# A change to a kernel

A Trainium2 kernel in Tile. Each change is traced through the code before it is run; then its result is given, and at the end why.

## The inputs

From the reference program:

~~~python
D_MODEL = 1024
BATCH = 1
SEQ = 2048
DEPTH = 1
DEC_BATCH = 8
DEC_SEQ = 4
PAST_LEN = 16384
PAGE_SIZE = 128
N_META = 16
D_MIX = D_MODEL
D_BRANCH = D_MIX // 4
SSD_HEAD_DIM = 64
SSD_HEADS = D_BRANCH // SSD_HEAD_DIM
SSD_STATE = 64
SSD_GROUPS = 2
SSD_CONV = 4
SSD_CHUNK = 128
SSD_XBC = D_BRANCH + 2 * SSD_GROUPS * SSD_STATE
S5_GROUP = 16
S5_GROUPS = D_BRANCH // S5_GROUP
S5_STATE = 64
GDN_HEAD_DIM = 64
GDN_HEADS = D_BRANCH // GDN_HEAD_DIM
GDN_CONV = 4
GDN_CHUNK = 64
GDN_QKV = 3 * D_BRANCH
HG_HEAD_DIM = 64
HG_HEADS = D_BRANCH // HG_HEAD_DIM
HG_CHUNK = 64
_IN_SIZES = (D_BRANCH, SSD_XBC, SSD_HEADS,
             D_BRANCH, D_BRANCH,
             D_BRANCH, GDN_QKV, GDN_HEADS, GDN_HEADS,
             D_BRANCH, D_BRANCH, D_BRANCH, D_BRANCH)
D_IN = 8 * D_BRANCH + SSD_XBC + GDN_QKV + SSD_HEADS + 2 * GDN_HEADS
DN_ALPHA = (2 * DEPTH) ** 0.25
DN_BETA = (8 * DEPTH) ** -0.25
LN_EPS = 1e-5
RMS_EPS = 1e-6
L2_EPS = 1e-6
_first_inputs = setup_inputs
~~~

The reference program's inputs, by name, type and shape:

~~~text
x_prompt: float32 [1, 2048, 1024]
x_sample: float32 [8, 4, 1024]
state_ssd: float32 [1, 8, 4, 64, 64]
state_ssd_conv: float32 [1, 8, 3, 512]
state_s5_re: float32 [1, 8, 16, 64]
state_s5_im: float32 [1, 8, 16, 64]
state_gdn: float32 [1, 8, 4, 64, 64]
state_gdn_conv: float32 [1, 8, 3, 768]
state_hgrn: float32 [1, 8, 4, 64, 64]
meta_tokens: float32 [16, 1024]
ln_in_g: float32 [1024]
ln_in_b: float32 [1024]
w_in: float32 [1, 1024, 3340]
ssd_conv_w: float32 [1, 4, 512]
ssd_conv_b: float32 [1, 512]
ssd_dt_bias: float32 [1, 4]
ssd_a_log: float32 [1, 4]
ssd_d: float32 [1, 4]
ssd_norm_g: float32 [1, 4, 64]
s5_lam_re: float32 [1, 16, 64]
s5_lam_im: float32 [1, 16, 64]
s5_log_dt: float32 [1, 16]
s5_b_re: float32 [1, 16, 64, 16]
s5_b_im: float32 [1, 16, 64, 16]
s5_c_re: float32 [1, 16, 16, 64]
s5_c_im: float32 [1, 16, 16, 64]
s5_d: float32 [1, 16, 16]
s5_glu_w: float32 [1, 256, 256]
s5_glu_b: float32 [1, 256]
gdn_conv_w: float32 [1, 4, 768]
gdn_conv_b: float32 [1, 768]
gdn_a_log: float32 [1, 4]
gdn_dt_bias: float32 [1, 4]
gdn_norm_g: float32 [1, 4, 64]
hg_lb_raw: float32 [1, 256]
hg_norm_g: float32 [1, 4, 64]
w_out: float32 [1, 1024, 1024]
ln_g: float32 [1, 1024]
ln_b: float32 [1, 1024]
~~~

## The kernel

This version passes the check below. Parts that the changes do not touch are left out, as marked.

~~~python
import math
from contextlib import ExitStack
import concourse.bass as bass
import concourse.tile as tile
from concourse import mybir
from concourse.masks import make_identity
import concourse._compat as _compat
def _quiet(msg, *args, **kwargs):
    kwargs.pop("level", None)
_compat.warn_once_per_call_stack = _quiet
_compat.log.warn_once_per_call_stack = _quiet
try:
# ... lines 13 to 21 left out
PSUM = bass.MemoryType.PSUM
DRAM = bass.MemoryType.DRAM
MUL, ADD, SUB = ALU.mult, ALU.add, ALU.subtract
DM = 1024
SEQ = 2048
META = 16
DB = 8
DS = 4
TP = SEQ + META
NS = DB * DS
TT = TP + NS
NT = 17
NSEG = DB + 1
LN_EPS = 1e-5
# ... lines 36 to 42 stand in the diff
    0, 256, 768, 772, 1028, 1284, 1540, 2308, 2312, 2316, 2572, 2828, 3084)
def tw(t):
    return 128 if t < 16 else 48
def dap(ap, off, dims):
    return bass.AP(tensor=ap.tensor, offset=ap.offset + off, ap=[list(d) for d in dims])
class Kern:
    def __init__(self, tc, a, o):
        self.tc, self.nc, self.a, self.o = tc, tc.nc, a, o
        nc = tc.nc
# ... lines 52 to 57 stand in the diff
    def mm(self, out, lhsT, rhs, start=True, stop=True, **kw):
        self.PE.matmul(out, lhsT, rhs, start=start, stop=stop, **kw)
    def consts(self, cp, ps):
        nc, V, S, G = self.nc, self.V, self.S, self.G
# ... lines 62 to 67 left out
        G.affine_select(out=self.triu, in_=self.ones, compare_op=ALU.is_ge, fill=0.0,
                        base=0, pattern=[[1, 128]], channel_multiplier=-1)
        self.negm = cp.tile([128, 128], F32, name="negm")
        V.tensor_scalar(self.negm, self.triu, -1.0, 1e30, op0=ADD, op1=MUL)
        self.hsel = cp.tile([128, 2], F32, name="hsel")
# ... lines 73 to 79 left out
        G.affine_select(out=e9, in_=e9, compare_op=ALU.is_ge, fill=0.0,
                        base=-12, pattern=[[1, 48]], channel_multiplier=-4)
        G.affine_select(out=e9, in_=e9, compare_op=ALU.is_ge, fill=0.0,
                        base=15, pattern=[[-1, 48]], channel_multiplier=4)
        V.memset(e9[0:1, 0:16], 1.0)
        p = ps.tile([128, 512], F32, name="px")
# ... lines 86 to 88 left out
        p = ps.tile([128, 512], F32, name="px")
# ... lines 90 to 97 left out
        a, V = self.a, self.V
# ... lines 99 to 121 left out
        p = ps.tile([128, 512], F32, name="px")
# ... lines 123 to 126 left out
        self.cw = {}
# ... lines 128 to 148 left out
        p = ps.tile([128, 512], F32, name="px")
# ... lines 150 to 160 left out
    def ln_stats(self, pool, xt, n):
        V = self.V
        st = pool.tile([128, 2, 6], F32, name="lnst")
# ... lines 164 to 169 left out
        rs = pool.tile([128, 1], F32, name="lnrs")
        self.G.tensor_tensor(rs[:n], ve[:n], self.mhalf[:n, 0:1], ALU.pow)
        return mv, rs
    def load_norm_x(self, xp, sp, t, grow, brow):
        V, G = self.V, self.G
        n = tw(t)
        xt = xp.tile([128, DM], F32, name="xt")
        for r0, k, src in self.x_rows(t):
            self.ld(xt[r0:r0 + k], src)
        mv, rs = self.ln_stats(sp, xt, n)
        V.tensor_scalar(xt[:n], xt[:n], mv[:n, 0:1], rs[:n, 0:1], op0=SUB, op1=MUL)
        G.tensor_tensor(xt[:n], xt[:n], grow[:n], MUL)
# ... lines 182 to 198 stand in the diff
            for kk in range(4):
                raw = wp.tile([128, 2, 524], F32, name="wtr", bufs=2)
                for c0, src, n in ((0, C_UB, 256), (256, C_ID, 256), (512, C_DT, 4), (516, C_A, 4), (520, C_B, 4)):
                    self.ld(raw[:, :, c0:c0 + n],
                            w_in[0, 256 * kk:256 * kk + 256, src:src + n].rearrange("(k p) c -> p k c", p=128))
                S.copy(wth[:, 2 * kk:2 * kk + 2], raw)
                V.tensor_tensor(wtl[:, 2 * kk:2 * kk + 2], raw, wth[:, 2 * kk:2 * kk + 2].bitcast(F32), SUB)
            xh, xl = self.xh, self.xl
            for t in range(NT):
                n = tw(t)
                t0 = 128 * t
                xt = self.load_norm_x(xp, sp, t, grow, brow)
                self.st(self.xn_d[t0:t0 + n], xt[:n])
                for hf in range(2):
                    p = ps.tile([128, 512], F32, name="px")
                    pv = p.rearrange("p (k c) -> p k c", k=4)
# ... lines 215 to 220 left out
                pu = pj.tile([128, 512], F32, name="pj")
                pi = pj.tile([128, 512], F32, name="pj")
# ... lines 223 to 235 left out
    def gates(self, cp, sp, ps):
        V, S = self.V, self.S
        W = 12
        def T(w=8, name=None, pool=None):
# ... lines 240 to 246 left out
        S.activation(e, ab, AF.Exp, scale=-1.0)
# ... lines 248 to 258 left out
        V.scalar_tensor_tensor(p, p, 1.0, z, op0=ADD, op1=MUL)
        V.tensor_scalar(p, p, 2.0, None, op0=MUL)
# ... lines 261 to 270 left out
        b1 = T(4, "g_b1")
# ... lines 272 to 276 left out
        pa = ps.tile([128, 512], F32, name="px")
# ... lines 278 to 303 left out
        pc = ps.tile([128, 512], F32, name="px")
# ... lines 305 to 310 left out
        for i, (t0, k) in enumerate(((0, 8), (8, 8), (16, 1))):
            pt = ps.tile([128, 512], F32, name="px")
            self.tr(pt[:16 * k, 0:128], rw[:, t0:t0 + k, :].rearrange("p t c -> p (t c)"))
            rs = sp.tile([128, 128], F32, name="g_rs", bufs=2)
            V.tensor_copy(rs[:16 * k], pt[:16 * k, 0:128])
            self.st(self.rows_d[t0:t0 + k].rearrange("t c i -> (t c) i"), rs[:16 * k])
    def proj(self, c0):
        V, S, a = self.V, self.S, self.a
        raw = self.wp.tile([128, 8, 128], F32, name="wraw", bufs=1)
        self.ld(raw, a["w_in"][0, :, c0:c0 + 128].rearrange("(k p) c -> p k c", p=128))
        wh = self.wp.tile([128, 8, 128], F32R, name="wh")
        S.copy(wh, raw)
        wl = self.wp.tile([128, 8, 128], F32R, name="wl")
        V.tensor_tensor(wl, raw, wh.bitcast(F32), SUB)
        for nb, (t0, n) in enumerate(BLK):
            p = self.pj.tile([128, 512], F32, name="pj")
            i = 0
            for k in range(8):
                for w, x in ((wh, self.xh), (wh, self.xl), (wl, self.xh)):
# ... lines 330 to 368 stand in the diff
        V.tensor_scalar(r[:48, 16], pv[:48, 16], L2_EPS, None, op0=ADD)
        rf = r.rearrange("p t h -> p (t h)")
        G.tensor_tensor(rf, rf, self.mhalf[:, 0:2 * NT], ALU.pow)
        if scale != 1.0:
# ... lines 373 to 385 stand in the diff
        n = tw(t)
        d = pool.tile([128, nh, 128], F32, name=tag)
        self.ld(d[:n, :, :n], dap(self.rows_d, (t * 16 + rows0) * 128, [[0, n], [128, nh], [1, n]]))
        m = self.negm if t < 16 else self.negm_t
        G.tensor_tensor(d[:n, :, :n], d[:n, :, :n], m[:n, None, :n].to_broadcast([n, nh, n]), ADD)
        for h in range(nh):
            S.activation(d[:n, h, :n], d[:n, h, :n], AF.Exp, bias=self.nac[:n, t, rows0 + h:rows0 + h + 1])
        return d
    def c_pre(self, p, k, q):
        V = self.V
        for t in range(NT):
            n = tw(t)
            t0 = 128 * t
            dec = self.decay(self.fp, "cdec", t, 4 + 2 * p, 2)
            pks = []
            ma = self.fp.tile([128, 2, 2, 128], F32, name="cma")
            for h in range(2):
                pk = self.pk.tile([128, 2, 256], F32, name="pk")
# ... lines 404 to 413 left out
    def base_inv(self):
        V, G = self.V, self.G
        for bt in range(3):
            nchunk = 8 if bt < 2 else 1
            npar = 16 * nchunk if bt < 2 else 8
            big = self.rp.tile([128, BIG], F32, name="raw")
            D = big[:, 0:1024].rearrange("p (j i) -> p j i", j=32)
            T = big[:, 1024:2048].rearrange("p (i c) -> p i c", i=32)
            if bt < 2:
                for c in range(8):
                    for h in range(4):
                        self.ld(D[16 * c + 4 * h:16 * c + 4 * h + 4],
                                dap(self.ma_d[8 * bt + c], h * 128, [[32 * 1024 + 32, 4], [1024, 32], [1, 32]]))
            else:
                G.memset(big[:8, 0:1024], 0.0)
                for h in range(4):
                    self.ld(D[2 * h:2 * h + 1], dap(self.ma_d[16], h * 128, [[0, 1], [1024, 32], [1, 32]]))
                    self.ld(D[2 * h + 1:2 * h + 2, 0:16, 0:16],
                            dap(self.ma_d[16], h * 128 + 32 * 1024 + 32, [[0, 1], [1024, 16], [1, 16]]))
            G.memset(big[:npar, 1024:2048], 0.0)
            G.memset(big[:npar, 1024:2048:33], 1.0)
            tmp = self.fp.tile([128, 256], F32, name="bit", bufs=1)
            for j in range(31):
                m = 31 - j
                tv = tmp[:npar, 0:m * (j + 1)].rearrange("p (i c) -> p i c", i=m)
# ... lines 439 to 445 stand in the diff
            else:
                for h in range(4):
                    for j in range(2):
                        self.st(self.tb_d[j, 16, h, 0:2], big[2 * h:2 * h + 2, 1024 * j:1024 * j + 1024])
# ... lines 450 to 456 stand in the diff
        V, S, G = self.V, self.S, self.G
        def fn(z, p):
            S.activation(z, p, AF.Silu)
            if br != "B":
                V.tensor_scalar(z, z, self.gn[br][:, j:j + 1], None, op0=MUL)
        self.stream_out(c0 + 128 * j, [(fn, self.z_d["ABCD".index(br) * 2 + j])])
# ... lines 463 to 484 stand in the diff
                self.stream_out(C_QD + 128 * j, [(lambda z, p: S.activation(z, p, AF.Silu), self.qfk_d[j])])
            for j in range(2):
# ... lines 487 to 490 left out
                def fk(z, p):
                    S.activation(z, p, AF.Sigmoid, scale=-1.0)
# ... lines 493 to 496 left out
            for j in range(2):
                self.z_tile("D", j, C_ZD)
            for g, (i0, ni, op, os_) in enumerate(((0, 4, 3, 10), (4, 6, 7, 14))):
# ... lines 500 to 506 stand in the diff
    def exp_acc(self, pool, dst, x):
        V = self.V
        sh = list(dst.shape)
# ... lines 510 to 515 left out
        V.tensor_scalar(n, n, MAGIC, None, op0=ADD)
# ... lines 517 to 519 left out
        V.tensor_scalar(dst, r, 1.0 / 5040.0, None, op0=MUL)
        for k in (720.0, 120.0, 24.0, 6.0, 2.0, 1.0):
            V.scalar_tensor_tensor(dst, dst, 1.0 / k, r, op0=ADD, op1=MUL)
        V.tensor_scalar(dst, dst, 1.0, None, op0=ADD)
        V.tensor_scalar(n, n, 127.0, 8388608.0, op0=ADD, op1=MUL)
        V.tensor_copy(i, n)
        V.tensor_tensor(dst, dst, i.bitcast(F32), MUL)
    def b_setup(self, bp, tp, ps):
        V, S, G, a = self.V, self.S, self.G, self.a
        TWO_PI = 2.0 * math.pi
        def P(name):
            return bp.tile([128, 16], F32, name=name)
# ... lines 532 to 535 left out
        p = ps.tile([128, 512], F32, name="pb")
# ... lines 537 to 551 left out
        V.tensor_scalar(k, k, MAGIC, None, op0=ADD)
        V.tensor_scalar(k, k, -MAGIC, None, op0=ADD)
        r = P("br")
        c1 = 6.28125
        c2 = 0.0019350051879882812
# ... lines 557 to 563 left out
        V.tensor_scalar(m, r2, math.pi, None, op0=ALU.is_gt)
# ... lines 565 to 602 left out
        b1 = tp.tile([128, 16, 16], F32, name="bs_b1")
        b2 = tp.tile([128, 16, 16], F32, name="bs_b2")
# ... lines 605 to 621 left out
        for dst, n1, n2 in ((Xc, "s5_c_re", "s5_c_im"), (Yc, "s5_c_im", "s5_c_re")):
# ... lines 623 to 625 left out
            p = ps.tile([128, 512], F32, name="pb")
# ... lines 627 to 632 left out
        tw9 = tp.tile([128, 16, 9, 16], F32, name="bs_w9")
# ... lines 634 to 640 left out
        self.W1 = bp.tile([128, 16, 128], F32, name="W1")
        for gq in range(4):
            wt = tp.tile([128, 4, 8, 16], F32, name="bs_wt")
            wu = tp.tile([128, 4, 8, 16], F32, name="bs_wu")
            for g in range(4):
                gg = 4 * gq + g
                s8 = [128, 8, 16]
                V.tensor_tensor(wt[:, g], X[:, gg:gg + 1, :].to_broadcast(s8), self.rev(pr, gg).to_broadcast(s8), MUL)
                V.tensor_tensor(wu[:, g], Y[:, gg:gg + 1, :].to_broadcast(s8), self.rev(pi, gg).to_broadcast(s8), MUL)
            V.tensor_tensor(wt, wt, wu, ADD)
            p = ps.tile([128, 512], F32, name="pb")
# ... lines 652 to 659 stand in the diff
        for gq in range(4):
            p = ps.tile([128, 512], F32, name="pb")
# ... lines 662 to 672 stand in the diff
        vr, vi = P("bvr"), P("bvi")
        for _ in range(3):
# ... lines 675 to 677 left out
        self.cosT = bp.tile([128, 16, 65], F32, name="cosT")
        self.sinT = bp.tile([128, 16, 65], F32, name="sinT")
# ... lines 680 to 703 left out
        for dst, src in ((self.l8i, pi[:, 8]), (self.l4i, pi[:, 4])):
            V.tensor_copy(dst, src)
            V.tensor_scalar(dst[0:64], dst[0:64], -1.0, None, op0=MUL)
        self.H0 = bp.tile([128, 16], F32, name="bH0")
        V.memset(self.H0, 0.0)
        self.gw = bp.tile([128, 2, 256], F32, name="gluw")
# ... lines 710 to 712 left out
    def swap(self, dst, src):
        self.st(dst[0:64], src[64:128])
# ... lines 715 to 757 stand in the diff
                gp = 4 * hq + g
                for k in range(2):
                    for gh in range(2):
                        gg = 8 * gh + gp
                        o = p[64 * gh:64 * gh + 64, 128 * g:128 * g + 128]
                        if k == 0:
                            self.mm(o, U[:, gp, gh, :], self.Tz[:, gg], start=True, stop=False)
                        else:
                            self.mm(o, H[:, gg, 0:64], self.Pw[:, gg, 1:9].rearrange("p d q -> p (d q)"),
# ... lines 767 to 773 stand in the diff
                self.tr(p[:, 128 * i:128 * i + 128], Yg[:, 4 * iq + i].rearrange("p g q -> p (g q)"))
            pv = p.rearrange("p (i h c) -> p i h c", i=4, h=2)
            for gh in range(2):
                V.tensor_copy(y5[:, gh, :, 4 * iq:4 * iq + 4].rearrange("p c i -> p i c"), pv[:, :, gh, :])
# ... lines 778 to 784 stand in the diff
            for k in range(2):
                self.mm(p[:, 0:n], self.gw[:, k, 128 * e:128 * e + 128], y5[:, k, 0:n], start=(k == 0), stop=(k == 1))
            sg = tp.tile([128, 512], F32, name="b_sg")
# ... lines 788 to 802 stand in the diff
            self.tr(p[:, 18 * g:18 * g + 18], ug[:, g].rearrange("p j q -> p (j q)"))
        U = tp.tile([128, 16, 18], F32, name="b_Ut")
        S.copy(U, p[:, 0:288].rearrange("p (g c) -> p g c", g=16))
        p = ps.tile([128, 512], F32, name="pb")
        for g in range(16):
            self.mm(p[:, 18 * g:18 * g + 18], self.W1[:, g, :], U[:, g, :])
        Vt = tp.tile([128, 16, 18], F32, name="b_Vt")
        S.copy(Vt, p[:, 0:288].rearrange("p (g c) -> p g c", g=16))
# ... lines 811 to 813 left out
        p = ps.tile([128, 512], F32, name="pb")
# ... lines 815 to 820 left out
        def step(dst, src, w, lr, li, v):
            sh = [128, w, 16]
            self.swap(hs[:, 0:w], src)
            V.tensor_tensor(dst, src, lr[:, None, :].to_broadcast(sh), MUL)
            V.tensor_tensor(tm[:, 0:w], hs[:, 0:w], li[:, None, :].to_broadcast(sh), MUL)
            V.tensor_tensor(dst, dst, tm[:, 0:w], ADD)
            V.tensor_tensor(dst, dst, v.rearrange("p g c -> p c g"), ADD)
        step(H[:, 1:2], H[:, 0:1], 1, self.l8r, self.l8i, Vt[:, :, 0:1])
        step(H[:, 10:11], H[:, 1:2], 1, self.l8r, self.l8i, Vt[:, :, 1:2])
        fs = tp.tile([128, 8, 16], F32, name="b_fs")
        step(fs, H[:, 2:10], 8, self.l4r, self.l4i, Vt[:, :, 10:18])
        p = ps.tile([128, 512], F32, name="pb")
# ... lines 833 to 835 left out
        V.tensor_copy(so[:16, 0], p[:16, 0:128])
        V.tensor_copy(so[:, 1], p[:, 128:256])
# ... lines 838 to 844 stand in the diff
                gg = 4 * gq + g
                o = p[:10, 128 * g:128 * g + 128]
                self.mm(o, U[:, gg, 0:10], self.Tz[:, gg], start=True, stop=False)
                self.mm(o, H[:, 0:10, gg], self.Pw[:, gg, 1:9].rearrange("p d q -> p (d q)"), start=False, stop=True)
            S.activation(Yg[:, :, 4 * gq:4 * gq + 4, :].rearrange("p i g q -> p g i q"),
                         p[:10].rearrange("p (g i q) -> p g i q", g=4, i=8), AF.Gelu_apprx_tanh)
        y5 = tp.tile([128, 2, 48], F32, name="b_y5t")
        p = ps.tile([128, 512], F32, name="pb")
        for i in range(8):
            for gh in range(2):
                q = 10 * (2 * i + gh)
                self.tr(p[:, q:q + 10], Yg[:, i, 8 * gh:8 * gh + 8, :].rearrange("p g q -> p (g q)"))
        pv = p[:, 0:160].rearrange("p (i h c) -> p i h c", i=8, h=2)
# ... lines 858 to 861 left out
    def ep_load(self, t):
        n = tw(t)
        ep = self.tp.tile([128, 4, 128], F32, name="ep")
        for h in range(2):
            self.ld(ep[64 * h:64 * h + 64, :, :n],
                    dap(self.rows_d, (t * 16 + 8 + h) * 128, [[0, 64], [256, 4], [1, n]]))
        return ep
    def a_chunk(self, t, ep, y6):
        V, S, G = self.V, self.S, self.G
        tp, n, t0 = self.tp, tw(t), 128 * t
# ... lines 872 to 874 left out
        L = self.decay(tp, "a_L", t, 0, 4)
        p = self.pa.tile([128, 512], F32, name="pa")
# ... lines 877 to 883 left out
        bt = tp.tile([128, 128], F32, name="a_bt")
        S.copy(bt[:n], p[:n, 256:384])
        scs = [self.pa.tile([128, 512], F32, name="pa") for _ in range(2)]
# ... lines 887 to 891 left out
        p = self.pa.tile([128, 512], F32, name="pa")
# ... lines 893 to 911 left out
            p = self.pa.tile([128, 512], F32, name="pa")
# ... lines 913 to 932 left out
                p = self.pa.tile([128, 512], F32, name="pa")
# ... lines 934 to 940 left out
    def c_chunk(self, t, ep, y6):
        V, S, G = self.V, self.S, self.G
        tp, n, t0 = self.tp, tw(t), 128 * t
# ... lines 944 to 957 left out
        if not tail:
# ... lines 959 to 962 left out
            v1 = [self.pc.tile([128, 4, 32], F32, name="pc") for _ in range(2)]
            v1s = tp.tile([128, 4, 32], F32, name="c_v1")
            for h in range(4):
                for b in range(2):
                    lo, hi = slice(64 * b, 64 * b + 32), slice(64 * b + 32, 64 * b + 64)
                    self.mm(v1[b][hi, h], MT[lo, h, hi], Tc[lo, h], tile_position=(64 * b, 64 * b + 32))
            for b in range(2):
                hi = slice(64 * b + 32, 64 * b + 64)
                S.copy(v1s[hi], v1[b][hi])
            x1 = [self.pc.tile([128, 4, 32], F32, name="pc") for _ in range(2)]
            for h in range(4):
                for b in range(2):
                    lo, hi = slice(64 * b, 64 * b + 32), slice(64 * b + 32, 64 * b + 64)
                    self.mm(x1[b][lo, h], v1s[hi, h], N[hi, h, hi], tile_position=(64 * b + 32, 64 * b))
            for b in range(2):
                lo, hi = slice(64 * b, 64 * b + 32), slice(64 * b + 32, 64 * b + 64)
                S.copy(N[lo, :, hi], x1[b][lo])
            p = self.pc.tile([128, 512], F32, name="pc")
# ... lines 981 to 985 left out
            p = self.pc.tile([128, 512], F32, name="pc")
# ... lines 987 to 991 left out
            p = self.pc.tile([128, 512], F32, name="pc")
# ... lines 993 to 1000 left out
        p = self.pc.tile([128, 512], F32, name="pc")
# ... lines 1002 to 1008 left out
        p = self.pc.tile([128, 512], F32, name="pc")
        rp = p[:, 0:256].rearrange("p (g d) -> p g d", g=2)
# ... lines 1011 to 1023 left out
        p = self.pc.tile([128, 512], F32, name="pc")
# ... lines 1025 to 1029 left out
        p = self.pc.tile([128, 512], F32, name="pc")
# ... lines 1031 to 1042 left out
            p2 = self.pc.tile([128, 512], F32, name="pc")
# ... lines 1044 to 1051 left out
            p = self.pc.tile([128, 512], F32, name="pc")
# ... lines 1053 to 1064 left out
    def tail_state(self, S9, kd, vflat, pool, tag, cdf):
        V, tp = self.V, self.tp
# ... lines 1067 to 1071 left out
        for g in range(2):
            for s3 in range(3):
# ... lines 1074 to 1079 left out
                pv = p[:, 0:384].rearrange("p (s d) -> p s d", s=3)
# ... lines 1081 to 1084 left out
    def d_group(self, t0c, nch, y6s):
        V, S, G = self.V, self.S, self.G
        tp = self.tp
# ... lines 1088 to 1090 left out
        t0 = 128 * t0c
# ... lines 1092 to 1105 left out
        p = self.pd.tile([128, 512], F32, name="pd")
        pv = p[:, 0:4 * nch].rearrange("p (c h) -> p c h", h=4)
# ... lines 1108 to 1120 left out
        while s < lim:
# ... lines 1122 to 1125 left out
            p = self.pd.tile([128, 512], F32, name="pd")
# ... lines 1127 to 1132 left out
            pa = p[:, 0:4 * nch * w].rearrange("p (a b r) -> p a b r", a=4 * nch, b=nb)
# ... lines 1134 to 1161 left out
            p = self.pd.tile([128, 512], F32, name="pd")
# ... lines 1163 to 1166 left out
            p = self.pd.tile([128, 512], F32, name="pd")
# ... lines 1168 to 1177 left out
                p = self.pd.tile([128, 512], F32, name="pd")
# ... lines 1179 to 1191 left out
                p2 = self.pd.tile([128, 512], F32, name="pd")
# ... lines 1193 to 1204 left out
    def final(self, t, y6):
        V, S, G, tp = self.V, self.S, self.G, self.tp
        n, t0 = tw(t), 128 * t
        sq = tp.tile([128, 6, 128], F32, name="f_sq")
        S.activation(sq[:, :, :n], y6[:, :, :n], AF.Square)
        p = self.pa.tile([128, 512], F32, name="pa")
        for i in range(6):
            self.mm(p[:n, 2 * i:2 * i + 2], sq[:, i, :n], self.hsel)
        r = tp.tile([128, 12], F32, name="f_r")
        if n < 128:
            V.memset(r, 1.0)
        V.tensor_scalar(r[:n], p[:n, 0:12], 1.0 / 64.0, RMS_EPS, op0=MUL, op1=ADD)
        G.tensor_tensor(r, r, self.mhalf[:, 0:12], ALU.pow)
        p = self.pa.tile([128, 512], F32, name="pa")
        self.tr(p[:12, 0:128], r)
        rs = tp.tile([12, 128], F32, name="f_rs")
        V.tensor_copy(rs, p[:12, 0:128])
        self.st(self.r_d[t], rs)
        R = tp.tile([128, 6, 128], F32, name="f_R")
        for h in range(2):
            self.ld(R[64 * h:64 * h + 64, :, :n], dap(self.r_d, t * 12 * 128 + h * 128, [[0, 64], [256, 6], [1, n]]))
        z = tp.tile([128, 6, 128], F32, name="f_z")
# ... lines 1227 to 1237 stand in the diff
        for half in range(2):
            h = op.tile([128, 8, 512], F32R, name=f"woh{half}")
            l = op.tile([128, 8, 512], F32R, name=f"wol{half}")
            for kk in range(4):
                raw = op.tile([128, 2, 512], F32, name="wor", bufs=1)
                self.ld(raw, a["w_out"][0, 256 * kk:256 * kk + 256, 512 * half:512 * half + 512]
                        .rearrange("(k p) c -> p k c", p=128))
                self.S.copy(h[:, 2 * kk:2 * kk + 2], raw)
                self.V.tensor_tensor(l[:, 2 * kk:2 * kk + 2], raw, h[:, 2 * kk:2 * kk + 2].bitcast(F32), SUB)
# ... lines 1247 to 1255 stand in the diff
        V.tensor_tensor(ml[:, :, :n], mx[:, :, :n], mh[:, :, :n].bitcast(F32), SUB)
        xt = self.xop.tile([128, DM], F32, name="xt")
        self.ld(xt[:n], self.xn_d[128 * t:128 * t + n])
        for half in range(2):
            wh, wl = self.wo[half]
            p = po.tile([128, 512], F32, name="po")
            i = 0
            for k in range(8):
                for l, w in ((mh, wh), (mh, wl), (ml, wh)):
                    self.mm(p[:n], l[:, k, :n], w[:, k, :], start=(i == 0), stop=(i == 23))
                    i += 1
            c = slice(512 * half, 512 * half + 512)
            V.scalar_tensor_tensor(xt[:n, c], xt[:n, c], ALPHA, p[:n], op0=MUL, op1=ADD)
        mv, rs = self.ln_stats(self.xop, xt, n)
        V.tensor_scalar(xt[:n], xt[:n], mv[:n, 0:1], rs[:n, 0:1], op0=SUB, op1=MUL)
        G.tensor_tensor(xt[:n], xt[:n], self.go[:n], MUL)
        G.tensor_tensor(xt[:n], xt[:n], self.bo[:n], ADD)
        yp, ys = self.o[0][0], self.o[1].rearrange("b s d -> (b s) d")
        if t == 0:
            self.st(yp[0:112], xt[16:128])
        elif t < 16:
            self.st(yp[128 * t - 16:128 * t + 112], xt)
        else:
            self.st(yp[2032:2048], xt[0:16])
            self.st(ys, xt[16:48])
    def chunk_setup(self, sp):
        V, G, a = self.V, self.G, self.a
# ... lines 1283 to 1304 left out
        V, G, a = self.V, self.G, self.a
# ... lines 1306 to 1327 left out
    def tail_store(self, br):
        o = self.o
        for g in range(2):
            for h in range(2):
# ... lines 1332 to 1336 left out
                self.st(o[op][0, 0, hd], src[:, 0])
                self.st(dap(o[os_], hd * 4096, [[64, 64], [16384, 8], [1, 64]]), src[:, 1:9])
    def run(self):
        tc, nc = self.tc, self.nc
        with ExitStack() as ctx:
            dr = ctx.enter_context(tc.tile_pool(name="dram", bufs=1, space=DRAM))
            cp = ctx.enter_context(tc.tile_pool(name="cp", bufs=1))
            self.u_d = dr.tile([TT, 256], F32, name="u_d")
            self.xn_d = dr.tile([TT, DM], F32, name="xn_d")
            self.v_d = dr.tile([TT, 256], F32, name="v_d")
            self.rows_d = dr.tile([NT, 16, 128], F32, name="rows_d")
            self.nrm_d = [dr.tile([NT, 2, 128], F32, name=f"nrm{i}") for i in range(4)]
            self.qkv_d = dr.tile([6, 128, TT], F32, name="qkv_d")
# ... lines 1350 to 1356 stand in the diff
            self.gat = cp.tile([128, NT, 12], F32, name="gat")
# ... lines 1358 to 1408 stand in the diff
                    self.tail_load(br)
                    if br == "C":
                        self.c_chunk(16, ep, y6)
                    elif br == "A":
                        self.a_chunk(16, ep, y6)
# ... lines 1414 to 1421 stand in the diff
        "s5_b_im", "s5_c_re", "s5_c_im", "s5_d", "s5_glu_w", "s5_glu_b", "gdn_conv_w", "gdn_conv_b", "gdn_a_log",
        "gdn_dt_bias", "gdn_norm_g", "hg_lb_raw", "hg_norm_g", "w_out", "ln_g", "ln_b"]
_OUTS = [((1, 2048, 1024), "float32"), ((8, 4, 1024), "float32"),
# ... lines 1425 to 1449 left out
~~~

## The check

Each version is built for the chip and then run in the instruction-level simulator with its race detector on. The run must end, and the outputs must be finite and agree with the reference within bounds. A version can fail by a data race, a semaphore race, a deadlock, NaN or inf, wrong values, a read of memory that it has not written, or a refusal by the build. The simulator fills memory that was never written with NaN and refuses most reads of bytes that still belong to an earlier tile. Tile gives a tile its slot at its first write; tiles of one tag take their slots in the order in which the code first writes them, while other ready work may be reordered; a deadlock over slots is found when the kernel is built.

## Change 1, to the kernel above

~~~diff
--- before.py
+++ after.py
@@ -36,7 +36,7 @@
 RMS_EPS = 1e-6
 L2_EPS = 1e-6
 ALPHA = 2.0 ** 0.25
-BLK = [(0, 420), (420, 420), (840, 420), (1260, 420), (1680, 416)]
+BLK = [(0, 512), (512, 512), (1024, 384), (1408, 384), (1792, 304)]
 RAWW = 3 + TP + 7 * DB
 BIG = 2176
 C_ZA, C_XBC, C_DT, C_ZB, C_UB, C_ZC, C_QKV, C_B, C_A, C_ZD, C_QD, C_FD, C_ID = (
@@ -52,6 +52,8 @@
         self.V, self.S, self.G, self.PE = nc.vector, nc.scalar, nc.gpsimd, nc.tensor
         self.ld = nc.sync.dma_start
         self.st = nc.sync.dma_start
+    def pool(self, name, bufs, **kw):
+        return self.tc.tile_pool(name=name, bufs=bufs, reuse_waits="tile", **kw)
     def tr(self, out, in_):
         n = in_.shape[0]
         self.PE.transpose(out, in_, self.ident[:n, :n])
@@ -182,17 +184,17 @@
         G.tensor_tensor(xt[:n], xt[:n], brow[:n], ADD)
         return xt
     def bcast_row(self, pool, src, name):
-        t = pool.tile([128, DM], F32, name=name)
+        t = pool.tile([128, DM], F32, name=name, bufs=1)
         self.ld(t, dap(src, 0, [[0, 128], [1, DM]]))
         return t
     def phase1a(self, sp, ps, pj):
         nc, V, S, G, a = self.nc, self.V, self.S, self.G, self.a
         with ExitStack() as ctx:
             tc = self.tc
-            wp = ctx.enter_context(tc.tile_pool(name="wt", bufs=1))
-            xp = ctx.enter_context(tc.tile_pool(name="xp", bufs=3))
-            grow = self.bcast_row(wp, a["ln_in_g"], "grow")
-            brow = self.bcast_row(wp, a["ln_in_b"], "brow")
+            xp = ctx.enter_context(self.pool("xp", 3))
+            grow = self.bcast_row(xp, a["ln_in_g"], "grow")
+            brow = self.bcast_row(xp, a["ln_in_b"], "brow")
+            wp = ctx.enter_context(self.pool("wt", 1))
             w_in = a["w_in"]
             wth = wp.tile([128, 8, 524], F32R, name="wth")
             wtl = wp.tile([128, 8, 524], F32R, name="wtl")
@@ -330,39 +332,43 @@
                     self.mm(p[:, 0:n], w[:, k, :], x[:, k, t0:t0 + n], start=(i == 0), stop=(i == 23))
                     i += 1
             yield nb, t0, n, p
-    def conv_tile(self, i, c0):
-        V, S = self.V, self.S
+    def conv_tile(self, i, c0, nrm=None):
+        V, S, G = self.V, self.S, self.G
         raw = self.rp.tile([128, BIG], F32, name="raw")
         V.memset(raw[:, 0:3], 0.0)
         sv = raw[:, 3 + TP:RAWW].rearrange("p (b k) -> p b k", k=7)
         V.tensor_copy(sv[:, :, 0:3], self.hist[:, i].rearrange("p (b k) -> p b k", k=3))
+        acc = self.rp.tile([128, RAWW], F32, name="acc")
+        w, b = self.cw[i]
+        if nrm is not None:
+            pv = self.ps.tile([128, 512], F32, name="px")[:, 0:2 * NT].rearrange("p (t h) -> p t h", h=2)
         for nb, t0, n, p in self.proj(c0):
             m = min(n, TP - t0)
             S.copy(raw[:, 3 + t0:3 + t0 + m], p[:, 0:m])
+            hi = t0 + n
             if m < n:
                 S.copy(sv[:, :, 3:7], p[:, m:n].rearrange("p (b k) -> p b k", k=4))
-        V.tensor_copy(self.cst[:, i, 0:3], raw[:, TP:TP + 3])
-        V.tensor_copy(self.cst[:, i, 3:27].rearrange("p (b k) -> p b k", k=3), sv[:, :, 4:7])
-        w, b = self.cw[i]
-        acc = self.rp.tile([128, RAWW], F32, name="acc")
-        L = RAWW - 3
-        S.activation(acc[:, 0:L], raw[:, 3:3 + L], AF.Identity, bias=b, scale=w[3])
-        for k in range(3):
-            V.scalar_tensor_tensor(acc[:, 0:L], raw[:, k:k + L], w[k], acc[:, 0:L], op0=MUL, op1=ADD)
-        tmp = self.fp.tile([128, NS], F32, name="cvt")
-        av = acc[:, TP + 3:TP + 3 + 7 * DB].rearrange("p (b k) -> p b k", k=7)
-        S.activation(tmp.rearrange("p (b k) -> p b k", k=4), av[:, :, 0:4], AF.Silu)
-        S.activation(acc[:, 0:TP], acc[:, 0:TP], AF.Silu)
-        V.tensor_copy(acc[:, TP:TT], tmp)
-        return raw, acc
-    def l2n(self, raw, acc, dst, scale, nd):
-        V, S, G = self.V, self.S, self.G
-        S.activation(raw[:, 0:TT], acc[:, 0:TT], AF.Square)
-        p = self.ps.tile([128, 512], F32, name="px")
-        pv = p[:, 0:2 * NT].rearrange("p (t h) -> p t h", h=2)
-        for t in range(NT):
-            n = tw(t)
-            self.mm(pv[:n, t], raw[:, 128 * t:128 * t + n], self.hsel)
+                hi = RAWW - 3
+            G.tensor_scalar(acc[:, t0:hi], raw[:, 3 + t0:3 + hi], w[3], b, op0=MUL, op1=ADD)
+            for k in range(3):
+                V.scalar_tensor_tensor(acc[:, t0:hi], raw[:, k + t0:k + hi], w[k], acc[:, t0:hi], op0=MUL, op1=ADD)
+            S.activation(acc[:, t0:t0 + m], acc[:, t0:t0 + m], AF.Silu)
+            if m < n:
+                V.tensor_copy(self.cst[:, i, 0:3], raw[:, TP:TP + 3])
+                V.tensor_copy(self.cst[:, i, 3:27].rearrange("p (b k) -> p b k", k=3), sv[:, :, 4:7])
+                tmp = self.fp.tile([128, NS], F32, name="cvt")
+                av = acc[:, TP + 3:TP + 3 + 7 * DB].rearrange("p (b k) -> p b k", k=7)
+                S.activation(tmp.rearrange("p (b k) -> p b k", k=4), av[:, :, 0:4], AF.Silu)
+                V.tensor_copy(acc[:, TP:TT], tmp)
+            if nrm is not None:
+                G.tensor_tensor(raw[:, t0:t0 + n], acc[:, t0:t0 + n], acc[:, t0:t0 + n], MUL)
+                for t in range(t0 // 128, (t0 + n + 127) // 128):
+                    self.mm(pv[:tw(t), t], raw[:, 128 * t:128 * t + tw(t)], self.hsel)
+        if nrm is not None:
+            self.l2n(raw, acc, pv, *nrm)
+        return acc
+    def l2n(self, raw, acc, pv, dst, scale, nd):
+        V, G = self.V, self.G
         r = self.fp.tile([128, NT, 2], F32, name="l2r")
         V.memset(r[:, 16], 1.0)
         V.tensor_scalar(r[:, 0:16], pv[:, 0:16], L2_EPS, None, op0=ADD)
@@ -373,13 +379,14 @@
             V.tensor_scalar(rf, rf, scale, None, op0=MUL)
         pt = self.ps.tile([128, 512], F32, name="px")
         self.tr(pt[:2 * NT, 0:128], rf)
-        rs = self.fp.tile([2 * NT, 128], F32, name="l2s")
+        rs = self.fp.tile([2 * NT, 128], F32, name="l2s", bufs=1)
         V.tensor_copy(rs, pt[:2 * NT, 0:128])
         self.st(nd.rearrange("t h i -> (t h) i"), rs)
         for h in range(2):
             self.ld(raw[64 * h:64 * h + 64, 0:128 * NT],
                     dap(nd, h * 128, [[0, 64], [256, NT], [1, 128]]))
-        V.tensor_tensor(acc[:, 0:TT], acc[:, 0:TT], raw[:, 0:TT], MUL)
+        for t0, n in BLK:
+            V.tensor_tensor(acc[:, t0:t0 + n], acc[:, t0:t0 + n], raw[:, t0:t0 + n], MUL)
         self.st(dst, acc[:, 0:TT])
     def decay(self, pool, tag, t, rows0, nh):
         S, G = self.S, self.G
@@ -439,7 +446,7 @@
                 G.tensor_tensor(tv, D[:npar, j, j + 1:32, None].to_broadcast([npar, m, j + 1]),
                                 T[:npar, j:j + 1, 0:j + 1].to_broadcast([npar, m, j + 1]), MUL)
                 G.tensor_tensor(T[:npar, j + 1:32, 0:j + 1], T[:npar, j + 1:32, 0:j + 1], tv, ADD)
-            V.tensor_copy(D[:npar], T[:npar].rearrange("p i c -> p c i"))
+            G.tensor_copy(D[:npar], T[:npar].rearrange("p i c -> p c i"))
             if bt < 2:
                 for j, src in ((0, big[:, 0:1024]), (1, big[:, 1024:2048])):
                     self.st(self.tb_d[j, 8 * bt:8 * bt + 8].rearrange("t h b e -> (t h b) e"), src)
@@ -450,7 +457,7 @@
     def stream_out(self, c0, outs):
         for nb, t0, n, p in self.proj(c0):
             for fn, dst in outs:
-                z = self.fp.tile([128, 420], F32, name="zs")
+                z = self.fp.tile([128, 512], F32, name="zs")
                 fn(z[:, 0:n], p[:, 0:n])
                 self.st(dst[:, t0:t0 + n], z[:, 0:n])
     def z_tile(self, br, j, c0):
@@ -463,22 +470,20 @@
     def phase1b(self, sp):
         tc, V, S, G, a = self.tc, self.V, self.S, self.G, self.a
         with ExitStack() as ctx:
-            self.wp = ctx.enter_context(tc.tile_pool(name="wp", bufs=2))
-            self.rp = ctx.enter_context(tc.tile_pool(name="rp", bufs=2))
-            self.fp = ctx.enter_context(tc.tile_pool(name="fp", bufs=2))
+            self.wp = ctx.enter_context(self.pool("wp", 2))
+            self.rp = ctx.enter_context(self.pool("rp", 2))
+            self.fp = ctx.enter_context(self.pool("fp", 2))
             for p in range(2):
-                rk, k = self.conv_tile(4 + 2 + p, C_QKV + 256 + 128 * p)
-                rq, q = self.conv_tile(4 + p, C_QKV + 128 * p)
-                self.l2n(rk, k, self.qkv_d[2 + p], 1.0, self.nrm_d[2 * p])
-                self.l2n(rq, q, self.qkv_d[p], 0.125, self.nrm_d[2 * p + 1])
+                k = self.conv_tile(6 + p, C_QKV + 256 + 128 * p, (self.qkv_d[2 + p], 1.0, self.nrm_d[2 * p]))
+                q = self.conv_tile(4 + p, C_QKV + 128 * p, (self.qkv_d[p], 0.125, self.nrm_d[2 * p + 1]))
                 self.z_tile("C", p, C_ZC)
                 self.z_tile("B", p, C_ZB)
                 self.c_pre(p, k, q)
             for j in range(2):
-                _, v = self.conv_tile(4 + 4 + j, C_QKV + 512 + 128 * j)
+                v = self.conv_tile(8 + j, C_QKV + 512 + 128 * j)
                 self.st(self.qkv_d[4 + j], v[:, 0:TT])
             for j in range(4):
-                _, v = self.conv_tile(j, C_XBC + 128 * j)
+                v = self.conv_tile(j, C_XBC + 128 * j)
                 self.st(self.xbc_d[j], v[:, 0:TT])
             self.base_inv()
             for j in range(2):
@@ -500,7 +505,7 @@
                 for i in range(ni):
                     p = self.ps.tile([128, 512], F32, name="px")
                     self.tr(p[:27, 0:128], self.cst[:, i0 + i])
-                    s = self.fp.tile([27, 128], F32, name="cso")
+                    s = self.fp.tile([128, 512], F32, name="zs")[:27, 0:128]
                     V.tensor_copy(s, p[:27, 0:128])
                     self.st(self.o[op][0, 0, :, 128 * i:128 * i + 128], s[0:3])
                     self.st(self.o[os_][0].rearrange("b k c -> (b k) c")[:, 128 * i:128 * i + 128], s[3:27])
@@ -652,8 +657,7 @@
             for g in range(4):
                 self.tr(p[:, 128 * g:128 * g + 128], wt[:, g].rearrange("p j q -> p (j q)"))
             S.copy(self.W1[:, 4 * gq:4 * gq + 4], p.rearrange("p (g n) -> p g n", g=4))
-        kp = tp.tile([16, 16, 256], F32, name="bs_kp")
-        G.memset(kp[:, :, 0:128], 0.0)
+        kp = tp.tile([16, 16, 128], F32, name="bs_w9")
         dd = tp.tile([16, 16, 16], F32, name="bs_dd")
         self.ld(dd, dap(a["s5_d"], 0, [[0, 16], [16, 16], [1, 16]]))
         V.tensor_tensor(dd, dd, self.ident[:16, None, :16].to_broadcast([16, 16, 16]), MUL)
@@ -662,11 +666,12 @@
             for g in range(4):
                 gg = 4 * gq + g
                 self.mm(p[:16, 128 * g:128 * g + 128], X[:, gg, :], self.Pw[:, gg, 0:8].rearrange("p d q -> p (d q)"))
-            S.copy(kp[:, 4 * gq:4 * gq + 4, 128:256], p[:16].rearrange("p (g n) -> p g n", g=4))
-        V.tensor_tensor(kp[:, :, 128:144], kp[:, :, 128:144], dd, ADD)
+            S.copy(kp[:, 4 * gq:4 * gq + 4], p[:16].rearrange("p (g n) -> p g n", g=4))
+        V.tensor_tensor(kp[:, :, 0:16], kp[:, :, 0:16], dd, ADD)
         self.Tz = bp.tile([128, 16, 128], F32, name="Tz")
+        G.memset(self.Tz, 0.0)
         for j in range(8):
-            self.st(self.Tz[16 * j:16 * j + 16], kp[:, :, 128 - 16 * j:256 - 16 * j])
+            self.st(self.Tz[16 * j:16 * j + 16, :, 16 * j:128], kp[:, :, 0:128 - 16 * j])
         ur, ui = P("bur"), P("bui")
         V.tensor_copy(ur, cs)
         V.tensor_copy(ui, sn)
@@ -715,43 +720,43 @@
         self.st(dst[64:128], src[0:64])
     def b_main(self, blk, bp, tp, ps):
         V, S, G = self.V, self.S, self.G
-        ut = tp.tile([128, 8, 128], F32, name="b_ut")
+        ut = tp.tile([128, 8, 128], F32, name="b1")
         for gh in range(2):
             self.ld(ut[64 * gh:64 * gh + 64],
                     dap(self.u_d, 512 * blk * 256 + 128 * gh, [[8 * 256, 64], [256, 8], [1, 128]]))
-        ug = tp.tile([128, 8, 8, 16], F32, name="b_ug")
+        ug = tp.tile([128, 8, 8, 16], F32, name="b2")
         V.tensor_copy(ug.rearrange("p g j q -> p j g q"), ut.rearrange("p j (g q) -> p j g q", q=16))
-        U = tp.tile([128, 8, 2, 64], F32, name="b_U")
+        U = tp.tile([128, 8, 2, 64], F32, name="b3")
         for hq in range(2):
             p = ps.tile([128, 512], F32, name="pb")
             for g in range(4):
                 gp = 4 * hq + g
                 self.tr(p[:, 128 * g:128 * g + 128], ug[:, gp].rearrange("p j q -> p (j q)"))
             S.copy(U[:, 4 * hq:4 * hq + 4], p.rearrange("p (g h c) -> p g h c", g=4, h=2))
-        Vt = tp.tile([128, 16, 64], F32, name="b_V")
+        Vt = tp.tile([128, 16, 64], F32, name="b4")
         for gh in range(2):
             p = ps.tile([128, 512], F32, name="pb")
             for gp in range(8):
                 self.mm(p[:, 64 * gp:64 * gp + 64], self.W1[:, 8 * gh + gp, :], U[:, gp, gh, :])
             S.copy(Vt[:, 8 * gh:8 * gh + 8], p.rearrange("p (g c) -> p g c", g=8))
-        Vs = tp.tile([128, 16, 64], F32, name="b_Vs")
+        Vs = tp.tile([128, 16, 64], F32, name="b5")
         self.swap(Vs, Vt)
-        d1 = tp.tile([128, 16, 65], F32, name="b_d1")
+        d1 = tp.tile([128, 16, 65], F32, name="b6")
         V.tensor_copy(d1[:, :, 0:1], self.H0[:, :, None])
         V.tensor_tensor(d1[:, :, 1:65], Vt, self.cosT[:, :, 1:65], MUL)
         G.tensor_tensor(Vs, Vs, self.sinT[:, :, 1:65], MUL)
         V.tensor_tensor(d1[:, :, 1:65], d1[:, :, 1:65], Vs, ADD)
-        Gt = tp.tile([128, 16, 65], F32, name="b_G")
+        Gt = tp.tile([128, 16, 65], F32, name="b4")
         V.tensor_tensor_scan(Gt.rearrange("p g c -> p (g c)"), self.rdec.rearrange("p g c -> p (g c)"),
                              d1.rearrange("p g c -> p (g c)"), 0.0, MUL, ADD)
-        Gs = tp.tile([128, 16, 65], F32, name="b_Gs")
+        Gs = tp.tile([128, 16, 65], F32, name="b5")
         self.swap(Gs, Gt)
         H = d1
         V.tensor_tensor(H, Gt, self.cosT, MUL)
         G.tensor_tensor(Gs, Gs, self.sinT, MUL)
         V.tensor_tensor(H, H, Gs, SUB)
         V.tensor_copy(self.H0[:, :, None], H[:, :, 64:65])
-        Yg = tp.tile([128, 8, 8, 16], F32, name="b_Yg")
+        Yg = tp.tile([128, 8, 8, 16], F32, name="b1")
         for hq in range(2):
             p = ps.tile([128, 512], F32, name="pb")
             for g in range(4):
@@ -767,7 +772,7 @@
                                     start=False, stop=True)
             S.activation(Yg[:, :, 4 * hq:4 * hq + 4, :].rearrange("p i g q -> p g i q"),
                          p.rearrange("p (g i q) -> p g i q", g=4, i=8), AF.Gelu_apprx_tanh)
-        y5 = tp.tile([128, 2, 64, 8], F32, name="b_y5")
+        y5 = tp.tile([128, 2, 64, 8], F32, name="b2")
         for iq in range(2):
             p = ps.tile([128, 512], F32, name="pb")
             for i in range(4):
@@ -778,7 +783,7 @@
         self.b_glu(tp, ps, y5.rearrange("p h c i -> p h (c i)"), 512 * blk, 512)
     def b_glu(self, tp, ps, y5, t0, n):
         V, S = self.V, self.S
-        z = tp.tile([128, 2, 512], F32, name="b_z")
+        z = tp.tile([128, 2, 512], F32, name="b4")
         self.ld(z[:, :, 0:n], self.z_d[2:4, :, t0:t0 + n].rearrange("j p t -> p j t"))
         for e in range(2):
             p = ps.tile([128, 512], F32, name="pb")
@@ -788,15 +793,15 @@
             S.activation(sg[:, 0:n], p[:, 0:n], AF.Sigmoid, bias=self.glub[:, e:e + 1])
             V.tensor_tensor(z[:, e, 0:n], z[:, e, 0:n], sg[:, 0:n], MUL)
             V.tensor_tensor(z[:, e, 0:n], z[:, e, 0:n], y5[:, e, 0:n], MUL)
-        self.st(self.yb_d[:, :, t0:t0 + n].rearrange("j p t -> p j t"), z[:, :, 0:n])
+        self.st(self.mix_d[2:4, :, t0:t0 + n].rearrange("j p t -> p j t"), z[:, :, 0:n])
     def b_tail(self, bp, tp, ps):
         V, S, G, a = self.V, self.S, self.G, self.a
-        ut = tp.tile([18, 8, 256], F32, name="b_Vs")
+        ut = tp.tile([18, 8, 256], F32, name="b5")
         V.memset(ut, 0.0)
         self.ld(ut[0:2], dap(self.u_d, 2048 * 256, [[8 * 256, 2], [256, 8], [1, 256]]))
         for j in range(2):
             self.ld(ut[2 + 8 * j:10 + 8 * j, 4 * j:4 * j + 4], dap(self.u_d, TP * 256, [[4 * 256, 8], [256, 4], [1, 256]]))
-        ug = tp.tile([18, 16, 8, 16], F32, name="b_Gs")
+        ug = tp.tile([18, 16, 8, 16], F32, name="b5")
         V.tensor_copy(ug.rearrange("p g j q -> p j g q"), ut.rearrange("p j (g q) -> p j g q", q=16))
         p = ps.tile([128, 512], F32, name="pb")
         for g in range(16):
@@ -838,7 +843,7 @@
         for j in range(2):
             self.st(self.o[4 + j][0, 0], so[:16, 0, 64 * j:64 * j + 64])
             self.st(self.o[11 + j][0].rearrange("b g n -> (b g) n"), so[:, 1, 64 * j:64 * j + 64])
-        Yg = tp.tile([10, 8, 16, 16], F32, name="b_Yg")
+        Yg = tp.tile([10, 8, 16, 16], F32, name="b1")
         for gq in range(4):
             p = ps.tile([128, 512], F32, name="pb")
             for g in range(4):
@@ -1227,11 +1232,9 @@
         self.ld(z[:, 0:2, :n], self.z_d[0:2, :, t0:t0 + n].rearrange("j p t -> p j t"))
         self.ld(z[:, 2:6, :n], self.z_d[4:8, :, t0:t0 + n].rearrange("j p t -> p j t"))
         V.tensor_tensor(y6[:, :, :n], y6[:, :, :n], R[:, :, :n], MUL)
-        mx = self.mxp.tile([128, 8, 128], F32, name="mx")
-        self.ld(mx[:, 2:4, :n], self.yb_d[:, :, t0:t0 + n].rearrange("j p t -> p j t"))
-        V.tensor_tensor(mx[:, 0:2, :n], y6[:, 0:2, :n], z[:, 0:2, :n], MUL)
-        V.tensor_tensor(mx[:, 4:8, :n], y6[:, 2:6, :n], z[:, 2:6, :n], MUL)
-        return mx
+        V.tensor_tensor(y6[:, :, :n], y6[:, :, :n], z[:, :, :n], MUL)
+        self.st(self.mix_d[0:2, :, t0:t0 + n].rearrange("j p t -> p j t"), y6[:, 0:2, :n])
+        self.st(self.mix_d[4:8, :, t0:t0 + n].rearrange("j p t -> p j t"), y6[:, 2:6, :n])
     def out_setup(self, op):
         a = self.a
         self.wo = {}
@@ -1247,9 +1250,11 @@
             self.wo[half] = (h, l)
         self.go = self.bcast_row(op, a["ln_g"], "o_go")
         self.bo = self.bcast_row(op, a["ln_b"], "o_bo")
-    def out_chunk(self, t, mx, op, po):
+    def out_chunk(self, t, op, po):
         V, S, G = self.V, self.S, self.G
         n = tw(t)
+        mx = op.tile([128, 8, 128], F32, name="o_mx", bufs=2)
+        self.ld(mx[:, :, :n], self.mix_d[:, :, 128 * t:128 * t + n].rearrange("j p t -> p j t"))
         mh = op.tile([128, 8, 128], F32R, name="o_mh", bufs=1)
         ml = op.tile([128, 8, 128], F32R, name="o_ml", bufs=1)
         S.copy(mh[:, :, :n], mx[:, :, :n])
@@ -1350,7 +1355,7 @@
             self.xbc_d = dr.tile([4, 128, TT], F32, name="xbc_d")
             self.qfk_d = dr.tile([6, 128, TT], F32, name="qfk_d")
             self.z_d = dr.tile([8, 128, TT], F32, name="z_d")
-            self.yb_d = dr.tile([2, 128, TT], F32, name="yb_d")
+            self.mix_d = dr.tile([8, 128, TT], F32, name="mix_d")
             self.ma_d = [dr.tile([128, 2, 4, 128], F32, name=f"ma{t}") for t in range(NT)]
             self.tb_d = dr.tile([2, NT, 4, 4, 1024], F32, name="tb_d")
             self.r_d = dr.tile([NT, 12, 128], F32, name="r_d")
@@ -1358,51 +1363,48 @@
             self.V.memset(self.gat[:, 16], 0.0)
             self.cst = cp.tile([128, 10, 27], F32, name="cst")
             with ExitStack() as c1:
-                xk = c1.enter_context(tc.tile_pool(name="xk", bufs=1))
-                self.ps = c1.enter_context(tc.tile_pool(name="ps", bufs=2, space=PSUM))
-                self.pj = c1.enter_context(tc.tile_pool(name="pj", bufs=4, space=PSUM))
-                self.pk = c1.enter_context(tc.tile_pool(name="pk", bufs=2, space=PSUM))
+                xk = c1.enter_context(self.pool("xk", 1, side="right"))
+                self.ps = c1.enter_context(self.pool("ps", 2, space=PSUM))
+                self.pj = c1.enter_context(self.pool("pj", 4, space=PSUM))
+                self.pk = c1.enter_context(self.pool("pk", 2, space=PSUM))
                 self.xh = xk.tile([128, 8, TT], F32R, name="xh")
                 self.xl = xk.tile([128, 8, TT], F32R, name="xl")
                 self.consts(cp, self.ps)
-                with tc.tile_pool(name="sp0", bufs=1) as sp:
+                with self.pool("sp0", 1) as sp:
                     self.small_loads(cp, sp, self.ps)
-                with tc.tile_pool(name="sp1", bufs=3) as sp:
+                with self.pool("sp1", 3) as sp:
                     self.phase1a(sp, self.ps, self.pj)
-                with tc.tile_pool(name="sp2", bufs=1) as sp:
+                with self.pool("sp2", 1) as sp:
                     self.gates(cp, sp, self.ps)
                 self.phase1b(None)
-            with ExitStack() as cb:
-                bp = cb.enter_context(tc.tile_pool(name="bp", bufs=1))
-                bt = cb.enter_context(tc.tile_pool(name="btp", bufs=1))
-                pb = cb.enter_context(tc.tile_pool(name="pb", bufs=4, space=PSUM))
-                self.b_setup(bp, bt, pb)
-                for blk in range(4):
-                    self.b_main(blk, bp, bt, pb)
-                self.b_tail(bp, bt, pb)
             with ExitStack() as c2:
-                st = c2.enter_context(tc.tile_pool(name="st", bufs=1))
-                self.tp = c2.enter_context(tc.tile_pool(name="tp", bufs=1))
-                self.mxp = c2.enter_context(tc.tile_pool(name="mxp", bufs=1))
-                self.pa = c2.enter_context(tc.tile_pool(name="pa", bufs=2, space=PSUM))
-                self.pc = c2.enter_context(tc.tile_pool(name="pc", bufs=2, space=PSUM))
-                self.pd = c2.enter_context(tc.tile_pool(name="pd", bufs=2, space=PSUM))
+                st = c2.enter_context(self.pool("st", 1))
+                self.tp = c2.enter_context(self.pool("tp", 1))
+                self.pa = c2.enter_context(self.pool("pa", 2, space=PSUM))
+                self.pc = c2.enter_context(self.pool("pc", 2, space=PSUM))
+                self.pd = c2.enter_context(self.pool("pd", 2, space=PSUM))
+                self.st9 = st
                 self.chunk_setup(st)
-                op = c2.enter_context(tc.tile_pool(name="op", bufs=1))
-                self.xop = c2.enter_context(tc.tile_pool(name="xop", bufs=2))
-                po = c2.enter_context(tc.tile_pool(name="po", bufs=2, space=PSUM))
+                with ExitStack() as cb:
+                    bp = cb.enter_context(self.pool("bp", 1, side="right"))
+                    pb = cb.enter_context(self.pool("pb", 2, space=PSUM))
+                    with self.pool("bs", 1, side="right") as bs:
+                        self.b_setup(bp, bs, pb)
+                    bt = cb.enter_context(self.pool("bt", 1, side="right"))
+                    for g in range(4):
+                        self.chunk_group(2 * g)
+                        self.b_main(g, bp, bt, pb)
+                    self.b_tail(bp, bt, pb)
+                op = c2.enter_context(self.pool("op", 1, side="right"))
+                self.xop = c2.enter_context(self.pool("xop", 2, side="right"))
+                po = c2.enter_context(self.pool("po", 2, space=PSUM))
                 self.out_setup(op)
-                for t0 in range(0, 16, 2):
-                    y6 = [self.tp.tile([128, 6, 128], F32, name="y6", bufs=4) for _ in range(2)]
-                    for c in range(2):
-                        ep = self.ep_load(t0 + c)
-                        self.c_chunk(t0 + c, ep, y6[c])
-                        self.a_chunk(t0 + c, ep, y6[c])
-                    self.d_group(t0, 2, y6)
-                    for c in range(2):
-                        mx = self.final(t0 + c, y6[c])
-                        self.out_chunk(t0 + c, mx, op, po)
-                self.st9 = st
+                for g in range(4, 8):
+                    self.chunk_group(2 * g)
+                    for t in range(3 * (g - 4), 3 * (g - 4) + 3):
+                        self.out_chunk(t, op, po)
+                for t in range(12, 16):
+                    self.out_chunk(t, op, po)
                 y6 = self.tp.tile([128, 6, 128], F32, name="y6", bufs=4)
                 ep = self.ep_load(16)
                 for br in "CAD":
@@ -1414,8 +1416,17 @@
                     else:
                         self.d_group(16, 1, [y6])
                     self.tail_store(br)
-                mx = self.final(16, y6)
-                self.out_chunk(16, mx, op, po)
+                self.final(16, y6)
+                self.out_chunk(16, op, po)
+    def chunk_group(self, t0):
+        y6 = [self.tp.tile([128, 6, 128], F32, name="y6", bufs=4) for _ in range(2)]
+        for c in range(2):
+            ep = self.ep_load(t0 + c)
+            self.c_chunk(t0 + c, ep, y6[c])
+            self.a_chunk(t0 + c, ep, y6[c])
+        self.d_group(t0, 2, y6)
+        for c in range(2):
+            self.final(t0 + c, y6[c])
 _INS = ["x_prompt", "x_sample", "state_ssd", "state_ssd_conv", "state_s5_re", "state_s5_im", "state_gdn",
         "state_gdn_conv", "state_hgrn", "meta_tokens", "ln_in_g", "ln_in_b", "w_in", "ssd_conv_w", "ssd_conv_b",
         "ssd_dt_bias", "ssd_a_log", "ssd_d", "ssd_norm_g", "s5_lam_re", "s5_lam_im", "s5_log_dt", "s5_b_re",
~~~

### Trace

1. The diff in order:
   - BLK: five new blocks, the widest 512.
   - `pool()` helper; `bcast_row` takes `bufs=1`; `grow`/`brow` move into pool `xp`.
   - `conv_tile`: conv, Silu and squares done per block, `pv` in a `px` bank held over the projection; `l2n` takes `pv`; `l2s` gets one buffer.
   - `base_inv`: one copy moves to G.
   - `stream_out`: `zs` is 512 wide; `cso` becomes a view of `zs`.
   - `phase1b`: pools and calls.
   - `b_setup`: `kp` is [16,16,128] under tag `bs_w9`; `Tz` is zeroed and written in part.
   - `b_main`, `b_glu`, `b_tail`: tags renamed `b1`..`b6`; `yb_d` becomes `mix_d`.
   - `final` and `out_chunk` communicate through `mix_d`.
   - `run`: B work interleaved with chunk groups, pools at `side="right"`.

2. BLK. 512+512+384+384+304 = 2096 = TT, with starts 0, 512, 1024, 1408, 1792. A 512-column fp32 output is 2048 bytes, exactly one PSUM bank. The `pj` tile is [128,512], so it fits.

3. `conv_tile`, block 0: t0=0, n=m=512, hi=512. Raw columns 3..514 are copied from PSUM; the conv reads `raw[:, k:k+512]`, k=0..2, and `raw[:, 3:515]`. Columns 0..2 come from the memset. The squares then overwrite raw 0..511. Does that destroy taps of block 1? Block 1 reads from column 512 upward, and 512..514 still hold block 0's copy. The overwritten range ends one column short of it.

4. Middle block, t0=1408, n=384: squares go to 1408..1791, the next block starts at 1792. Norm tiles run over range(11, 14). Last block: t0=1792, n=304, m=min(304, 272)=272, hi=2123-3=2120. The conv writes acc 1792..2119. `av` starts at 2067; its last group reads 2116..2119, all written. Columns 2120..2122 of acc are never read. `tmp` takes the whole of `av` before acc 2064..2095 is overwritten. `cst` reads raw 2064..2066 and the sample columns before the squares touch 1792..2095. Norm tiles are 14, 15, 16, the last with width 48. All 17 are met exactly once.

5. Are the norm matmuls in one bank harmful to each other? Each is a single start/stop matmul. The Trainium skill, PSUM page, states that `first_mm` clears bits and not data, so earlier columns survive. `pv` and `pt` take the two `px` buffers in `l2n`. PSUM in this phase is 2+4+2 = 8 banks.

6. G operands: `G.tensor_scalar` reads raw and the [P,1] scalars `w[3]` and `b`, writes acc; the square reads acc and writes raw; the `base_inv` copy works on `big`. All tiles touched are SBUF; no PSUM operand reaches GpSimd. `l2n` argument order: `pv, *nrm` gives dst, scale, nd, matching the signature.

7. `rp` tags: `k` holds one `acc` buffer, `q` the other; `c_pre(p, k, q)` comes before the next `conv_tile`. Nothing wants a third one early. In `fp`, `zs` grows by at most 2·(2048−1680)=736 bytes, while `cso` drops 1024 and `l2s` drops 512, so the pool shrinks.

8. `b_setup`. `tw9` is 16·9·16·4 = 9216 bytes, `kp` 16·128·4 = 8192, so the shared slot holds either. The printed lines after `kp` show no read of `tw9`; lines 634 to 640 and 680 to 703 are left out. Toeplitz check: formerly row block j, column c took `kp[128-16j+c]`, zero for c<16j. The new version zeroes `Tz` and writes columns 16j..127 from kp 0..127−16j. At j=7 that is 16 columns from 0..15. Same values; Tile orders the memset before the DMAs.

9. `b_main` under `bt`, `bufs` 1. Order per tag:
   - b1: `ut`, then `Yg`. `ut` is last read by the `ug` copy. Free in time.
   - b2: `ug`, then `y5`; `ug` ends at the transposes.
   - b3: `U` alone, live up to the `Tz` matmuls.
   - b4: `Vt`, `Gt`, `z`. The scan that first writes `Gt` reads `rdec` and `d1`, not `Vt`; `z` loads after `H` is made from `Gt`.
   - b5: `Vs`, `Gs`. `Gs` is first written by a swap from `Gt`, after `Vs` was added into `d1`.
   - b6: `d1`, aliased as `H`.
   In none of these does the first write of a newcomer read the old holder of its slot.

10. `b_tail` under the same pool, same test. `ut = tp.tile([18, 8, 256], F32, name="b5")` is written by a memset and three DMAs. Then `ug = tp.tile([18, 16, 8, 16], F32, name="b5")`, whose first write is `V.tensor_copy(ug.rearrange("p g j q -> p j g q"), ut.rearrange(...))`. Formerly the names were `b_Vs` and `b_Gs`, two slots. Is the name really the tag? The passing code relied on it: `name="px"` rotates over two buffers across functions. Is there a second buffer? `bt` is `self.pool("bt", 1, side="right")` and neither tile passes `bufs`, so b5 has one slot.

11. Following it: the slot holds `ut`. The copy must be given a b5 slot for `ug` before it issues. That slot is released only after every accessor of `ut`, and the last accessor is this very copy. The instruction waits on its own completion. No reordering helps, since the copy is the only first write of `ug` and also reads `ut`. The later transposes of `ug` and everything behind them stay blocked.

12. The rest. `mix_d` rows: 0:2 and 4:8 from `final`, 2:4 from `b_glu`. For g=4..7, `out_chunk` takes t 3(g−4)..+2, i.e. 0..11, then 12..15, all after their `final` and after all four `b_main` calls. PSUM: 2+2+2+2 with `pb`, then `po` takes the place of `pb`: 8 banks. `y6` and `z` line up: 0:2 is A, 2:6 is C and D. The space total with the right-side pools cannot be formed because many tiles are left out.

13. Weighing: arithmetic, lifetimes and DRAM coverage hold at every printed place except `b_tail`. There, source and destination of one copy share a single slot, which is certain on every schedule and is met while the kernel is built, before any value exists. The forecast is a deadlock over the b5 slot.

Verdict before the run: it deadlocks (chance of passing: 3 in 100).

### Result

The version deadlocked.

~~~text
DeadlockException: Deadlock detected!
Tile xt_10246 (needed by I-10247, InstDMACopy from kernel.py::1263) is waiting for a slot of tag 'xt' (without tag= or offset=, a tile's tag is its name) of pool 'xop' (bufs=2); all of that tag's slots are held by xt_10100, xt_10173.
Tile b5_9403 (needed by I-9404, InstTensorCopy from kernel.py::805) is waiting for a slot of tag 'b5' (without tag= or offset=, a tile's tag is its name) of pool 'bt' (bufs=1); all of that tag's slots are held by b5_9398.
If the tiles on a line above must be live at the same time, raise bufs= for their tag or give some of them another tag.
  line 1457, in kernel: with _tile.TileContext(nc) as tc:
~~~

## Trying a fix

Steps 10 and 11 found it: `b5_9403` is `ug`, the copy at line 805 is I-9404, and `b5_9398` is `ut`, which it reads. The `xt` line is likely backlog. `ug` needs another slot; `b1` already spans 8192 bytes for the tail's later `Yg`.

~~~diff
--- before.py
+++ after.py
@@ -802,5 +802,5 @@
         for j in range(2):
             self.ld(ut[2 + 8 * j:10 + 8 * j, 4 * j:4 * j + 4], dap(self.u_d, TP * 256, [[4 * 256, 8], [256, 4], [1, 256]]))
-        ug = tp.tile([18, 16, 8, 16], F32, name="b5")
+        ug = tp.tile([18, 16, 8, 16], F32, name="b1")
         V.tensor_copy(ug.rearrange("p g j q -> p j g q"), ut.rearrange("p j (g q) -> p j g q", q=16))
         p = ps.tile([128, 512], F32, name="pb")
~~~

The copy now reads `b5` and writes `b1`, whose last holder, `Yg` of `b_main`, ends at transposes issued earlier. The tail's `Yg` comes after the transposes of `ug`, so no newcomer reads the old holder. Both tail tiles need 16·8·16·4 = 8192 bytes, so the pool does not grow. The `xt` wait should clear once `b_tail` frees `pb` and the right side. Left-out users of `b1` and faults hidden by the deadlock remain a moderate risk. Chance of passing: 87 in 100.

The patched version passed the check.

The run confirms that `b5` was the only deadlock and that the `xt` line was backlog, which the try could only call likely. It gives no separate proof of the change's other hunks, and the patched version was not run on a chip. The patch cures the fault. In exchange, `ug` now waits for the last `Yg` of `b_main`. Moving `ut` to `b1` instead would also separate the pair.

## Why change 1 failed

The rule, from the slot behaviour stated with the check: a tile gets its slot at its first write, and with `bufs=1` that slot is free only after every accessor of its holder. An instruction that reads the holder therefore cannot be the first write of the next tile there. Before the change, two names, `b_Vs` and `b_Gs`, gave the same copy two slots.

On a chip. The build stops while the instructions are being ordered, so no program exists and nothing reaches a chip.

The trace in hindsight. The forecast was right, decided by steps 10 and 11.

Step 4 has one false phrase: "`tmp` takes the whole of `av`". The code reads `av[:, :, 0:4]`, 4 of each 7 columns, 32 in all; its other counts hold.

The trace did not foresee the `xt` line of the message, which went away with the one renamed tile. Step 8 leaned on left-out lines for the last reads of `tw9`, and step 12 for the layout of `y6`. The patched version keeps both and passes, which settles them for this check.

To carry over. When renaming tiles to share tags in a `bufs=1` pool, check each pair in every function that uses the pool: if the old tile is accessed by the instruction that first writes the new tile, or by one that must come after that write, the two need separate slots. With more buffers the same holds between a tile and the one whose slot it takes over.
